# A change to a kernel

A Trainium2 kernel in Tile. Each change is traced through the code before it is run; then its result is given, and at the end why.

## The inputs

From the reference program:

~~~python
D_MODEL = 1024
BATCH = 1
SEQ = 512
DEPTH = 2
CHUNK = 64
SB_HEADS = 4
SB_HEAD_DIM = 64
SB_BLOCK = 128
GDN_HEADS = 4
GDN_HEAD_DIM = 128
GDN_CONV = 4
SC_WIDTH = 256
SC_CONV = 3
D_FF = 2816
PLE_DIM = 256
LN_EPS = 1e-5
NORM_EPS = 1e-6
ALPHA = (2 * DEPTH) ** 0.25
BETA = (8 * DEPTH) ** -0.25
SB_WIDTH = SB_HEADS * SB_HEAD_DIM
GDN_WIDTH = GDN_HEADS * GDN_HEAD_DIM
MIX_WIDTH = SB_WIDTH + GDN_WIDTH + SC_WIDTH
OFF_SB = 3 * SB_WIDTH
OFF_GDN_QKV = OFF_SB + 3 * GDN_WIDTH
OFF_GDN_Z = OFF_GDN_QKV + GDN_WIDTH
OFF_GDN_A = OFF_GDN_Z + GDN_HEADS
OFF_GDN_B = OFF_GDN_A + GDN_HEADS
IN_COLS = OFF_GDN_B + 3 * SC_WIDTH
kernel_name = 'hybrid_streaming_encoder_block'
_drawn_inputs = setup_inputs
def setup_inputs(seed: int = 0) -> dict:
    key = jax.random.key(seed)
    ks = jax.random.split(key, 16)
    def nrm(k, shape, scale):
        return scale * jax.random.normal(k, shape, jnp.float32)
    dt = jnp.exp(jax.random.uniform(ks[9], (DEPTH, GDN_HEADS), jnp.float32,
                                    math.log(1e-3), math.log(1e-1)))
    return {
        'x': nrm(ks[0], (BATCH, SEQ, D_MODEL), 1.0),
        'p': nrm(ks[1], (DEPTH, BATCH, SEQ, PLE_DIM), 1.0),
        'ln_g': 1.0 + nrm(ks[2], (DEPTH, 4, D_MODEL), 0.02),
        'ln_b': nrm(ks[3], (DEPTH, 4, D_MODEL), 0.02),
        'ffn_w_in': nrm(ks[4], (DEPTH, 2, D_MODEL, 2 * D_FF), D_MODEL ** -0.5),
        'ffn_w_out': nrm(ks[5], (DEPTH, 2, D_FF, D_MODEL), BETA * D_FF ** -0.5),
        'mix_w_in': nrm(ks[6], (DEPTH, D_MODEL, IN_COLS), D_MODEL ** -0.5),
        'gdn_conv_w': nrm(ks[7], (DEPTH, GDN_CONV, 3 * GDN_WIDTH), GDN_CONV ** -0.5),
        'gdn_a_log': jnp.log(jax.random.uniform(ks[8], (DEPTH, GDN_HEADS), jnp.float32, 1.0, 16.0)),
        'gdn_dt_bias': jnp.log(jnp.expm1(dt)),
        'gdn_norm_w': 1.0 + nrm(ks[10], (DEPTH, GDN_HEAD_DIM), 0.02),
        'sc_conv_w': nrm(ks[11], (DEPTH, SC_CONV, SC_WIDTH), SC_CONV ** -0.5),
        'mix_w_out': nrm(ks[12], (DEPTH, MIX_WIDTH, D_MODEL), BETA * MIX_WIDTH ** -0.5),
        'ple_w_proj': nrm(ks[13], (DEPTH, PLE_DIM, D_MODEL), BETA * PLE_DIM ** -0.5),
        'ple_w_gate': nrm(ks[14], (DEPTH, D_MODEL, D_MODEL), D_MODEL ** -0.5),
        'ple_b_gate': nrm(ks[15], (DEPTH, D_MODEL), 0.02),
    }
def setup_inputs(seed=0):
    import zlib
    import numpy as np
    out = dict(_drawn_inputs(seed))
    spreads = {}
    factors = {'gdn_norm_w': 8.0, 'ple_b_gate': 8.0}
    for name, (base, spread) in spreads.items():
        noise = np.random.default_rng([zlib.crc32(name.encode()), seed]).standard_normal(out[name].shape)
        drawn = base * np.exp(spread * noise) if base else spread * noise
        out[name] = __import__('jax').numpy.asarray(drawn.astype(out[name].dtype))
    for name, factor in factors.items():
        out[name] = (out[name] * factor).astype(out[name].dtype)
    return out
~~~

## The kernel

This version passes the check below. Parts that the changes do not touch are left out, as marked.

~~~python
import math
from contextlib import ExitStack
import concourse.bass as bass
import concourse.tile as tile
from concourse import mybir
from concourse.masks import make_identity
from concourse._compat import with_exitstack
F16 = mybir.dt.float16
F32 = mybir.dt.float32
BF16 = mybir.dt.bfloat16
AF = mybir.ActivationFunctionType
ALU = mybir.AluOpType
PSUM = bass.MemoryType.PSUM
NOSYNC = mybir.DependencyInfo(mybir.DependencyClass.NoSync, mybir.DependencyReason.SCHED_ONLY)
P = 128
D = 1024
KD = D // P
S = 512
NT = S // P
# ... lines 20 to 24 left out
NORM_EPS = 1e-6
WS = 256.0
IWS = 1.0 / WS
class Block:
    def __init__(self, ctx, tc, ins, out):
        self.tc, self.nc, self.ins, self.out = tc, tc.nc, ins, out
        nc = self.nc
        pool = lambda name, **k: ctx.enter_context(tc.tile_pool(name=name, **k))
        self.const = pool("const", bufs=1)
        self.act = pool("act", bufs=1)
        self.rawp = pool("rawp", bufs=3)
        self.w2 = pool("w2", bufs=4)
        self.tmp = pool("tmp", bufs=6)
        self.small = pool("small", bufs=4)
        self.dram = pool("dram", bufs=2, space=bass.MemoryType.DRAM)
        self.psa = pool("psa", bufs=2, space=PSUM)
        self.psb = pool("psb", bufs=3, space=PSUM)
        self.psc = pool("psc", bufs=3, space=PSUM)
        self.pending, self.block_sums, self.put = [], [], 0
        self.constants()
    def bank(self, name, shape=(P, 512)):
        return self.psb.tile(list(shape), F32, name=name, tag="psb")
    def bank2(self, name, shape=(P, 512)):
        return self.psc.tile(list(shape), F32, name=name, tag="psc")
    def acc(self, name):
        return self.psa.tile([P, 512], F32, name=name, tag="psa")
    def t2(self, name, shape=(P, 512), dt=F32):
        return self.tmp.tile(list(shape), dt, name=name, tag="t2")
    def constants(self):
        nc, const = self.nc, self.const
        self.ident = const.tile([P, P], F32, name="ident")
        make_identity(nc, self.ident)
        self.mhalf = const.tile([P, 16], F32, name="mhalf")
        nc.gpsimd.memset(self.mhalf, -0.5)
        self.ones = const.tile([P, 1], F32, name="ones")
        nc.gpsimd.memset(self.ones, 1.0)
        def select(t, pattern, op, base, mult, fill=0.0):
            nc.gpsimd.affine_select(
                t, t, pattern=pattern, compare_op=op, fill=fill, base=base, channel_multiplier=mult
            )
        self.uin = const.tile([P, 2, 64], F32, name="uin")
        nc.gpsimd.memset(self.uin, 1.0)
        select(self.uin, [[64, 2], [1, 64]], ALU.is_ge, 0, -1)
        select(self.uin, [[-64, 2], [0, 64]], ALU.is_ge, 0, 1)
        self.lst = const.tile([P, 2, 64], F32, name="lst")
# ... lines 70 to 78 stand in the diff
            nc.gpsimd.memset(self.sel[64 * c : 64 * c + 64, c], 1.0)
        self.m1 = const.tile([P, 64], F32, name="m1")
        nc.vector.tensor_tensor(self.m1, self.uin[:, 0], self.uin[:, 1], op=ALU.add)
        self.upper = const.tile([P, 64], F32, name="upper")
        nc.vector.tensor_scalar(self.upper, self.m1, 1e30, None, op0=ALU.mult)
        self.lower = const.tile([P, 64], F32, name="lower")
        nc.vector.tensor_scalar(self.lower, self.m1, 1e30, -1e30, op0=ALU.mult, op1=ALU.add)
        self.chunk1 = const.tile([P, P], F32, name="chunk1")
        nc.vector.tensor_tensor(
            self.chunk1, self.uin.rearrange("p a b -> p (a b)"),
            self.lst.rearrange("p a b -> p (a b)"), op=ALU.add,
        )
        big = self.t2("masks", (P, 2, 4, 16))
        self.mask16 = const.tile([P, 64], F32, name="mask16")
        self.mask32 = const.tile([P, 64], F32, name="mask32")
        nc.gpsimd.memset(big, 1.0)
        select(big, [[-64, 2], [-16, 4], [0, 16]], ALU.is_ge, -16, 1)
        select(big, [[64, 2], [16, 4], [0, 16]], ALU.is_ge, 31, -1)
        nc.gpsimd.memset(big[:, :, 1::2], 0.0)
        nc.vector.tensor_tensor(
            self.mask16.rearrange("p (a b) -> p a b", b=16), big[:, 0], big[:, 1], op=ALU.add
        )
        big = self.t2("masks", (P, 2, 64))
# ... lines 102 to 105 left out
        nc.vector.tensor_tensor(self.mask32, big[:, 0], big[:, 1], op=ALU.add)
        self.later = const.tile([P, P], BF16, name="later")
        nc.gpsimd.memset(self.later, 0.0)
        select(self.later, [[1, P]], ALU.is_gt, 0, -1, fill=-1e30)
        self.identb = const.tile([P, P], BF16, name="identb")
        nc.vector.tensor_copy(self.identb, self.ident)
        self.ntri = const.tile([P, P], F16, name="ntri")
        nc.gpsimd.memset(self.ntri, -1.0)
        select(self.ntri, [[-1, P]], ALU.is_ge, 0, 1)
        self.nones = const.tile([P, P], F16, name="nones")
        nc.gpsimd.memset(self.nones, -1.0)
    def split(self, w, raw):
        for c in range(2):
            cs = slice(c * 1024, (c + 1) * 1024)
            self.split_part(w[:, 0, cs], w[:, 1, cs], raw[:, cs])
    def split_part(self, hi, lo, raw):
        return (
            self.nc.scalar.activation(hi, raw, AF.Copy, scale=WS),
# ... lines 124 to 127 left out
    def load_cols(self, src, c0, pool=None):
        raw = self.rawp.tile([P, 2048], F32, name="raw", tag="raw")
        self.nc.sync.dma_start(
            raw.rearrange("p (k f) -> p k f", k=KD),
            src[:, c0 : c0 + 256].rearrange("(k p) f -> p k f", p=P),
# ... lines 133 to 136 left out
    def load_rows(self, src, k, pool=None):
        raw = self.rawp.tile([P, 2048], F32, name="raw", tag="raw")
        self.loaded = self.nc.sync.dma_start(
            raw.rearrange("p (k f) -> p k f", k=2),
            src[k * P : (k + 2) * P, :].rearrange("(k p) f -> p k f", p=P),
        )
        w = (pool or self.w2).tile([P, 2, 2048], F16, name="w", tag="w")
        self.split(w, raw)
        return w.rearrange("p h (k f) -> p h k f", k=2)
    def ln_consts(self, i, j, pool, tag=None, after=None, **k):
        gb = pool.tile([P, 2, D], F32, name="ln_gb", tag=tag or "ln_gb", **k)
        g, b = gb[:, 0], gb[:, 1]
        dma = self.nc.sync.dma_start(g, self.ins["ln_g"][i, j : j + 1, :].to_broadcast([P, D]))
        self.nc.sync.dma_start(b, self.ins["ln_b"][i, j : j + 1, :].to_broadcast([P, D]))
# ... lines 151 to 153 left out
    def layer_norm(self, t, y, gb, last=False):
# ... lines 155 to 162 left out
        nc.vector.tensor_scalar(rs[:, 0:1], mv[:, 1:2], LN_EPS / ALPHA**2, None, op0=ALU.add)
        nc.gpsimd.tensor_tensor(rs[:, 1:2], rs[:, 0:1], self.mhalf[:, 0:1], op=ALU.pow)
        halves = [y[:, h * 512 : (h + 1) * 512] for h in range(2)]
        for h, yh in enumerate(halves):
# ... lines 167 to 169 left out
        for h, yh in enumerate(halves):
            nc.vector.scalar_tensor_tensor(
                yh, yh, rs[:, 1:2], b[:, h * 512 : (h + 1) * 512], op0=ALU.mult, op1=ALU.add
# ... lines 173 to 177 left out
        if not last:
            self.pending.append((self.xT, t, y, self.next_sums))
# ... lines 180 to 183 left out
    def to_T(self, xT, t, y, sums):
        nc = self.nc
        banks = []
        for h in range(2):
            ps = self.bank("ps_t", (P, 4, P))
            for k in range(4):
                c = h * 512 + k * P
                nc.tensor.transpose(ps[:, k], y[:, c : c + P], self.ident)
            hi, lo = (xT[:, q, 4 * h : 4 * h + 4, t * P : (t + 1) * P] for q in range(2))
            self.turned = (
                nc.scalar.activation(hi, ps, AF.Copy),
# ... lines 195 to 224 left out
    def ffn(self, i, f, j, last=False):
        nc = self.nc
        w_in, w_out = self.ins["ffn_w_in"][i, f], self.ins["ffn_w_out"][i, f]
        xT, x = self.xT, self.x
        xS = self.act.tile([P, 2, 4, 4, 2 * P], F16, name="xS", tag="xT", bufs=2)
        self.xT = self.act.tile([P, 2, KD, S], F16, name="xT", tag="xT", bufs=2)
        groups = [(0, 4), (4, 10), (10, 16), (16, MF)]
        with ExitStack() as ctx:
            pool = lambda name, bufs: ctx.enter_context(
                self.tc.tile_pool(name=name, bufs=bufs, reuse_waits="tile")
# ... lines 235 to 327 left out
            def step(new, old):
# ... lines 329 to 341 left out
                if new is not None:
                    C = self.acc("pC")[:, : 2 * P].rearrange("p (a c) -> p a c", a=2)
# ... lines 344 to 368 left out
    def load_quad(self, w_in, m):
# ... lines 370 to 385 left out
        def rest():
            for to, a, b in ((6, 0, 4), (4, 4, 5), (2, 0, 4), (3, 1, 2)):
                nc.vector.tensor_tensor(f[:, to], f[:, a], f[:, b], op=ALU.add)
            split(slice(4, 7), slice(2, 4))
        split(slice(0, 2))
        return w, rest
    def out_proj(self, t, aT, wo, n, scale):
        for h in range(2):
# ... lines 394 to 403 left out
            self.nc.vector.scalar_tensor_tensor(xs, po, scale, xs, op0=ALU.mult, op1=ALU.add)
    def ple(self, i, j, last=False):
        nc, ins, x, xT = self.nc, self.ins, self.x, self.xT
        self.xT = self.act.tile([P, 2, KD, S], F16, name="xT", tag="xT", bufs=2)
        with self.tc.tile_pool(name="ple", bufs=1, reuse_waits="tile") as pool, \
                self.tc.tile_pool(name="w1", bufs=5, reuse_waits="tile") as self.w1:
            pr = [self.t2("pr", (P, 2, 256)) for _ in range(2)]
            for h in range(2):
                nc.sync.dma_start(
                    pr[h], ins["p"][i, 0, 256 * h : 256 * h + 256].rearrange("(t p) e -> p t e", p=P)
                )
            wg = [self.load_rows(ins["ple_w_gate"][i], k, self.w1) for k in range(0, KD, 2)]
            wp = self.load_rows(ins["ple_w_proj"][i], 0, self.w1)
            bg = pool.tile([P, D], F32, name="bg")
            self.after(nc.sync.dma_start(bg, ins["ple_b_gate"][i : i + 1, :].to_broadcast([P, D])), self.loaded)
            gb = self.ln_consts(i, j, pool)
            pT = pool.tile([P, 2, 2, S], F16, name="pT")
            for t in range(NT):
                ts = slice(t * P, (t + 1) * P)
                pgs = [self.acc("pgate") for _ in range(2)]
                for h in range(2):
                    hs = slice(h * 512, (h + 1) * 512)
                    for m in range(KD):
                        self.mm3(
                            pgs[h], [xT[:, q, m, ts] for q in range(2)],
                            [wg[m // 2][:, q, m % 2, hs] for q in range(2)], m == 0, m == KD - 1,
                        )
                if t == 0:
                    for c in range(2):
                        ps = self.bank2("ps_p", (P, NT, P))
                        for tt in range(NT):
                            nc.tensor.transpose(
                                ps[:, tt], pr[tt // 2][:, tt % 2, c * P : (c + 1) * P], self.ident
                            )
                        hi = pT[:, 0, c].rearrange("p (t q) -> p t q", t=NT)
                        nc.scalar.activation(hi, ps, AF.Copy)
# ... lines 440 to 444 left out
                for h in range(2):
                    hs = slice(h * 512, (h + 1) * 512)
                    gt = self.t2("gate")
                    nc.vector.scalar_tensor_tensor(
                        gt, pgs[h], IWS, bg[:, hs], op0=ALU.mult, op1=ALU.add
                    )
                    nc.scalar.activation(gt, gt, AF.Sigmoid)
                    pp = self.bank2("pp")
                    for m in range(2):
                        self.mm3(
                            pp, [pT[:, q, m, ts] for q in range(2)],
                            [wp[:, q, m, hs] for q in range(2)], m == 0, m == 1,
# ... lines 457 to 460 left out
                    nc.vector.tensor_tensor(x[:, t, hs], x[:, t, hs], gt, op=ALU.add)
                self.layer_norm(t, x[:, t], gb, last)
    def mix(self, i, j, last=False):
        with self.tc.tile_pool(name="w1", bufs=5, reuse_waits="tile") as self.w1, \
                self.tc.tile_pool(name="mix", bufs=1, reuse_waits="tile") as pool:
            self.mix_body(i, j, last, pool)
    def after(self, later, earlier):
        self.tc.add_manual_dep(later.ins, earlier.ins.name, NOSYNC, reason="engine order")
    def silu(self, out, a, scale=1.0):
        self.silu_end = self.nc.scalar.activation(out, a, AF.Silu, scale=scale)
        self.after(self.silu_end, self.tables_end)
    def proj_T(self, w, xT, c, name):
        ps = self.acc(name)
        for k in range(KD):
            self.mm3(
                ps, [w[:, h, k, c * P : (c + 1) * P] for h in range(2)],
                [xT[:, h, k] for h in range(2)], k == 0, k == KD - 1,
            )
        return ps
    def mix_body(self, i, j, last, pool):
# ... lines 481 to 495 stand in the diff
        nc.sync.dma_start(raw, w_in[:, 512:768].rearrange("(k p) f -> p k f", p=P))
        wvab = self.rawp.tile([P, 2, KD, 264], F16, name="wvab", tag="raw")
        for k in (slice(0, 4), slice(4, 8)):
            self.split_part(wvab[:, 0, k, :256], wvab[:, 1, k, :256], raw[:, k])
        self.split_part(wvab[:, 0, :, 256:], wvab[:, 1, :, 256:], rab)
        ps = self.bank2("ps_rows", (P, 64))
        nc.tensor.transpose(ps[:, :55], rows, self.ident[:55, :55])
# ... lines 503 to 509 stand in the diff
        nc.vector.tensor_scalar(nega, nega, -1.0, None, op0=ALU.mult)
        sbv = pool.tile([P, NT, 256], F32, name="sbv")
        ab = pool.tile([P, NT, 8], F32, name="ab")
        for t in range(NT):
            if t == 3:
                self.flush()
            ts = slice(t * P, (t + 1) * P)
            pv = self.acc("pv")
            for k in range(KD):
                self.mm3(pv[:, :264], [xT[:, h, k, ts] for h in range(2)],
# ... lines 520 to 550 stand in the diff
        gc = pool.tile([P, G16], F32, name="gc")
        nc.vector.tensor_copy(gc, pe[:, 0])
        for a in range(2):
            a8 = slice(8 * a, 8 * a + 8)
            gm, d = self.t2("gm", (P, 8, C)), self.t2("gd", (P, 8, C))
            cols = lambda v, n: v.rearrange("p (a b) -> p a b", b=n).to_broadcast([P, 8, C])
            nc.vector.tensor_tensor(gm, cols(g16[:, a8], 1), cols(self.m1, C), op=ALU.mult)
            pl = self.bank("pl", (P, 8, C))
            nc.tensor.matmul(pl, self.chunk1, gm, start=True, stop=True)
            nc.vector.tensor_tensor(d, pl, cols(gc[:, a8], 1), op=ALU.subtract)
            nc.vector.tensor_tensor(gm, d, cols(self.upper, C), op=ALU.max)
            nc.scalar.activation(E[:, a8], gm, AF.Exp, scale=-1.0)
# ... lines 563 to 575 stand in the diff
            nc.scalar.activation(a, ps, AF.Copy, scale=w(3))
            for tap in (2, 1, 0):
                d = 3 - tap
                nc.vector.scalar_tensor_tensor(
                    a[:, d:], ps[:, : S - d], w(tap), a[:, d:], op0=ALU.mult, op1=ALU.add
                )
            return a
# ... lines 583 to 607 stand in the diff
        nc.vector.reciprocal(rk[:, 0], ssk)
        nc.vector.scalar_tensor_tensor(
# ... lines 610 to 637 stand in the diff
        dm = self.dram.tile([8, 16, 16, 16], F32, name="dm")
        for b in range(8):
            nc.sync.dma_start(
                dm[b].rearrange("g r j -> r g j"),
                M[16 * b : 16 * b + 16, :, 16 * (b % 4) : 16 * (b % 4) + 16],
            )
        mb = self.t2("mb", (P, 16, 16))
        nc.sync.dma_start(mb, dm.rearrange("b g r j -> (b g) r j"))
        X = self.t2("X", (P, 2, 16, 16))
        pr = self.t2("prod", (P, 16, 16))
        nc.gpsimd.memset(X[:, 0], 0.0)
        nc.gpsimd.memset(X[:, 0].rearrange("p i j -> p (i j)")[:, ::17], 1.0)
        for r in range(1, 16):
            nc.vector.tensor_tensor(
                pr[:, :r, :r], mb[:, r : r + 1, :r].to_broadcast([P, r, r]),
                X[:, 0, :r, :r].rearrange("p j c -> p c j"), op=ALU.mult,
            )
            nc.vector.tensor_reduce(
                X[:, 0, r, :r], pr[:, :r, :r], axis=mybir.AxisListType.X, op=ALU.add
            )
        nc.vector.tensor_copy(X[:, 1], X[:, 0].rearrange("p i j -> p j i"))
        dx = self.dram.tile([8, 2, 16, 16, 16], F32, name="dx")
        for u in range(2):
            nc.sync.dma_start(dx[:, u].rearrange("b g r j -> b g (r j)"), X[:, u])
        TU = self.rawp.tile([P, 2, G16, C], F32, name="TU", tag="raw")
# ... lines 663 to 672 left out
        qs = pool.tile([P, H, S], F16, name="qs", tag="m4", bufs=4)
        ks = pool.tile([P, H, S], F16, name="ks", tag="m4", bufs=4)
        kl = self.t2("kl", (P, 2, S), F16)
        rows_of = lambda e: slice(64 * e, 64 * e + 64)
        for hp in range(2):
            ps = self.proj_T(wq, xT, hp, "psb")
            for e in range(2):
                own, other, h = rows_of(e), rows_of(1 - e), 2 * hp + e
                nc.scalar.activation(qs[own, h], ps[own], AF.Copy, scale=0.125 * IWS)
# ... lines 682 to 684 left out
        for hp in range(2):
            ps = self.proj_T(wk, xT, hp, "psb")
            for e in range(2):
                own, other, h = rows_of(e), rows_of(1 - e), 2 * hp + e
                nc.scalar.activation(ks[own, h], ps[own], AF.Copy, scale=IWS)
                nc.vector.tensor_copy(ks[other, h], ks[own, h])
                nc.vector.scalar_tensor_tensor(
                    kl[own, hp], ps[own], IWS, ks[own, h], op0=ALU.mult, op1=ALU.subtract
                )
        mT = self.act.tile([P, 2, KD, S], F16, name="mT", tag="xT", bufs=2)
        hlb = self.w1.tile([P, 4, 2, 512], F16, name="hl", tag="w")
        pav, hls = [None] * 2, [[None] * NT for _ in range(H)]
        for n_u, (h, kts) in enumerate(((0, (2, 3)), (0, (1,)), (1, (2, 3)), (0, (0,)), (1, (1,)), (2, (2, 3)),
                       (1, (0,)), (2, (1,)), (3, (2, 3)), (2, (0,)), (3, (1,)), (3, (0,)))):
            hp, e = divmod(h, 2)
            es = slice(64 * e, 64 * e + 64)
            off = {k: 256 * (k == 3) for k in kts}
            n = 512 if kts == (0,) else 384
            zb = self.bank2("zb")[:, :n]
            zt = {k: zb[:, off[k] : off[k] + S - k * P] for k in kts}
            for k in kts:
                kc = slice(k * P, (k + 1) * P)
                nc.tensor.matmul(
                    zt[k], ks[:, h, kc], qs[:, h, k * P :],
                    start=k == kts[0], stop=False, skip_group_check=True,
                )
                nc.tensor.matmul(
                    zt[k], kl[es, hp, kc], qs[es, h, k * P :], start=False, stop=False,
# ... lines 713 to 718 left out
            l = pool.tile([P, 512], F32, name="sp", tag="cv", bufs=5)[:, :n]
            nc.vector.tensor_scalar(l, zb, 40.0, None, op0=ALU.min)
            self.after(nc.scalar.activation(l, l, AF.Exp), tables)
            nc.scalar.activation(l, l, AF.Ln, bias=1.0)
            nc.vector.tensor_tensor(l, zb, l, op=ALU.max)
            pair = hlb[:, n_u % 4]
            nc.scalar.activation(pair[:, 0, :n], l, AF.Copy)
            nc.vector.tensor_tensor(pair[:, 1, :n], l, pair[:, 0, :n], op=ALU.subtract)
            for k in kts:
                hls[h][k] = pair[:, :, off[k] : off[k] + S - k * P]
# ... lines 729 to 737 left out
            self.tables_end = nc.scalar.activation(at, zb, AF.Exp)
            if e == 0 and kts[0] == 2:
                pav[hp] = self.bank2("pav")
            for k in kts:
                a0 = at[:, off[k] : off[k] + S - k * P]
                nc.tensor.matmul(
                    pav[hp][es, k * P :], sbv[:, k, 64 * h : 64 * h + 64], a0,
                    start=k == 2, stop=k == 0, skip_group_check=True,
                )
            if e == 1 and kts == (0,):
                nc.scalar.activation(mT[:, 0, hp], pav[hp], AF.Copy)
                nc.vector.tensor_tensor(mT[:, 1, hp], pav[hp], mT[:, 0, hp], op=ALU.subtract)
        wh, wc, wb = ahead[2:] + [self.load_cols(w_in, OFF_SC)]
        hb, a = ([self.t2(n) for _ in range(2)] for n in ("hb", "sca"))
        for c in range(2):
            nc.scalar.activation(hb[c], self.proj_T(wh, xT, c, "psh"), AF.Copy, scale=IWS)
        for c in range(2):
            nc.vector.scalar_tensor_tensor(
                hb[c], self.proj_T(wc, xT, c, "psc"), IWS, hb[c], op0=ALU.mult, op1=ALU.mult
            )
            w = lambda tap: cw[:, 48 + 2 * tap + c : 49 + 2 * tap + c]
            nc.vector.tensor_scalar(a[c], hb[c], w(2), None, op0=ALU.mult)
            for tap in (1, 0):
                d = 2 - tap
                nc.vector.scalar_tensor_tensor(
                    a[c][:, d:], hb[c][:, : S - d], w(tap), a[c][:, d:], op0=ALU.mult, op1=ALU.add
                )
        for c in range(2):
            nc.vector.scalar_tensor_tensor(
                a[c], self.proj_T(wb, xT, c, "psbb"), IWS, a[c], op0=ALU.mult, op1=ALU.mult
            )
            nc.scalar.activation(mT[:, 0, 6 + c], a[c], AF.Copy)
            nc.vector.tensor_tensor(mT[:, 1, 6 + c], a[c], mT[:, 0, 6 + c], op=ALU.subtract)
        T, U = ([TU[:, u, 8 * a : 8 * a + 8] for a in range(2)] for u in range(2))
        Ms = pool.tile([P, G16, C], F32, name="Ms", tag="m4", bufs=4)
        nc.gpsimd.tensor_tensor(
            Ms, M, self.mask16.rearrange("p (a b) -> p a b", a=1).to_broadcast([P, G16, C]),
            op=ALU.mult,
        )
        nc.gpsimd.tensor_tensor(
            M, M, self.mask32.rearrange("p (a b) -> p a b", a=1).to_broadcast([P, G16, C]),
            op=ALU.mult,
        )
        def blocks(lhs, rhs, name):
            ps = self.bank(name, (P, 8, C))
            for n in range(8):
                for c in range(2):
                    cs = slice(64 * c, 64 * c + 64)
                    nc.tensor.matmul(
                        ps[cs, n], lhs[cs, n], rhs[cs, n], start=True, stop=True
                    )
            return ps
        Q = pool.tile([P, G16, C], F32, name="Q", tag="m4", bufs=4)
        def levels():
            for step, Mx in enumerate((Ms, M)):
                for a in range(2):
                    a8 = slice(8 * a, 8 * a + 8)
                    nc.scalar.activation(Q[:, a8], blocks(Mx[:, a8], U[a], "pq"), AF.Copy)
                    yield
                    pu = blocks(T[a], Q[:, a8], "pu")
                    if step == 0:
                        pt = blocks(Q[:, a8], T[a], "ptt")
                    nc.vector.tensor_tensor(U[a], U[a], pu, op=ALU.add)
                    if step == 0:
                        nc.vector.tensor_tensor(T[a], T[a], pt, op=ALU.add)
                    yield
                if step == 0:
                    yield
# ... lines 806 to 856 stand in the diff
            w = self.load_cols(w_in, OFF_Z + 256 * hp)
# ... lines 858 to 947 stand in the diff
                    gate(n // 2 - 1)
            gate(NT - 1)
        wo = [self.load_rows(ins["mix_w_out"][i], k, self.w1) for k in range(0, KD, 2)]
        gb = self.ln_consts(i, j, self.w2, tag="w", after=self.loaded)
        self.xT = self.act.tile([P, 2, KD, S], F16, name="xT", tag="xT", bufs=2)
        for t in range(NT):
            self.out_proj(t, lambda q, m: mT[:, q, m], wo, KD, IWS / ALPHA)
            self.flush()
            self.layer_norm(t, x[:, t], gb, last)
    def load_x(self):
        self.xT = self.act.tile([P, 2, KD, S], F16, name="xT", tag="xT", bufs=2)
        self.x = self.act.tile([P, NT, D], F32, name="x_tok")
        self.start = True
        for t in range(NT - 1):
            self.load_tile(self.xT, t)
        self.flush()
    def load_tile(self, xT, t):
        self.nc.sync.dma_start(self.x[:, t], self.ins["x"][0, t * P : (t + 1) * P, :])
        self.pending.append((xT, t, self.x[:, t], True))
    def load_start(self, w_in, xT):
        self.start = False
        raws = [self.rawp.tile([P, KD, 256], F32, name="raw", tag="raw") for _ in range(2)]
        ws = [self.w2.tile([P, 2, KD, 256], F16, name="w", tag="w") for _ in range(2)]
        for c in range(2):
            cs = slice(c * P, (c + 1) * P)
            for raw, w, c0 in zip(raws, ws, (0, DFF)):
# ... lines 974 to 977 left out
                for k in (slice(0, 4), slice(4, 8)):
# ... lines 979 to 981 left out
            if c == 0:
                self.load_tile(xT, NT - 1)
        return ws
@with_exitstack
def encoder_block(ctx: ExitStack, tc: tile.TileContext, ins, out, stages="fmfp", layers=range(DEPTH)):
    k = Block(ctx, tc, ins, out)
    n = [(i, j, s) for i in layers for j, s in enumerate(stages)]
# ... lines 989 to 998 left out
_INS = ["x", "p", "ln_g", "ln_b", "ffn_w_in", "ffn_w_out", "mix_w_in", "gdn_conv_w", "gdn_a_log",
        "gdn_dt_bias", "gdn_norm_w", "sc_conv_w", "mix_w_out", "ple_w_proj", "ple_w_gate", "ple_b_gate"]
# ... lines 1001 to 1015 left out
~~~

## The check

Each version is built for the chip and then run in the instruction-level simulator with its race detector on. The run must end, and the outputs must be finite and agree with the reference within bounds. A version can fail by a data race, a semaphore race, a deadlock, NaN or inf, wrong values, a read of memory that it has not written, or a refusal by the build. The simulator fills memory that was never written with NaN and refuses most reads of bytes that still belong to an earlier tile. Tile gives a tile its slot at its first write; tiles of one tag take their slots in the order in which the code first writes them, while other ready work may be reordered; a deadlock over slots is found when the kernel is built.

## Change 1, to the kernel above

~~~diff
--- before.py
+++ after.py
@@ -70,9 +70,6 @@
         nc.gpsimd.memset(self.lst, 1.0)
         select(self.lst, [[-64, 2], [-1, 64]], ALU.is_gt, 0, 1)
         select(self.lst, [[64, 2], [0, 64]], ALU.is_ge, 63, -1)
-        self.usw = const.tile([P, 2, 64], F32, name="usw")
-        nc.vector.tensor_copy(self.usw[:, 0], self.uin[:, 1])
-        nc.vector.tensor_copy(self.usw[:, 1], self.uin[:, 0])
         self.sel = const.tile([P, 2, P], F32, name="sel")
         nc.gpsimd.memset(self.sel, 0.0)
         for c in range(2):
@@ -481,15 +478,20 @@
         nc, ins, xT, x = self.nc, self.ins, self.xT, self.x
         sm = self.small
         w_in = ins["mix_w_in"][i]
-        H, C, G16 = 4, 64, NT * 4
+        H, C, NC, G16 = 4, 64, 2 * NT, NT * 4
+        halves = [slice(64 * e, 64 * e + 64) for e in range(2)]
+        heads = [(hp, e) for hp in range(2) for e in range(2)]
         OFF_Q, OFF_K, OFF_V, OFF_Z, OFF_AB, OFF_SC = 768, 1280, 1792, 2304, 2816, 2824
         rows = self.t2("rows", (55, P))
         nc.sync.dma_start(rows[0:48], ins["gdn_conv_w"][i].rearrange("t (c p) -> (t c) p", p=P))
         nc.sync.dma_start(rows[48:54], ins["sc_conv_w"][i].rearrange("t (c p) -> (t c) p", p=P))
         nc.sync.dma_start(rows[54:55], ins["gdn_norm_w"][i : i + 1, :])
-        hd = sm.tile([P, 2, H], F32, name="hd", bufs=1)
-        nc.sync.dma_start(hd[:, 0], ins["gdn_a_log"][i : i + 1, :].to_broadcast([P, H]))
-        nc.sync.dma_start(hd[:, 1], ins["gdn_dt_bias"][i : i + 1, :].to_broadcast([P, H]))
+        hd = sm.tile([P, 2, 2], F32, name="hd", bufs=1)
+        for e in range(2):
+            for n, name in enumerate(("gdn_a_log", "gdn_dt_bias")):
+                nc.sync.dma_start(
+                    hd[halves[e], n], ins[name][i : i + 1, e::2].to_broadcast([64, 2])
+                )
         rab = sm.tile([P, KD, 8], F32, name="rab", bufs=1)
         nc.sync.dma_start(rab, w_in[:, OFF_AB : OFF_AB + 8].rearrange("(k p) f -> p k f", p=P))
         raw = self.rawp.tile([P, KD, 256], F32, name="raw", tag="raw")
@@ -503,7 +505,7 @@
         cw = pool.tile([P, 64], F32, name="cw")
         nc.vector.tensor_scalar(cw[:, 0:48], ps[:, 0:48], IWS, None, op0=ALU.mult)
         nc.vector.tensor_copy(cw[:, 48:55], ps[:, 48:55])
-        nega = pool.tile([P, H], F32, name="nega")
+        nega = pool.tile([P, 2], F32, name="nega")
         tables = nc.scalar.preload_act_table_set("natural_log_exp_and_others")
         self.after(tables, self.ffn_end)
         self.after(nc.scalar.activation(nega, hd[:, 0], AF.Exp), tables)
@@ -520,31 +522,37 @@
                          [wvab[:, h, k] for h in range(2)], k == 0, k == KD - 1)
             nc.vector.tensor_scalar(ab[:, t], pv[:, 256:264], IWS, None, op0=ALU.mult)
             nc.scalar.activation(sbv[:, t], pv[:, :256], AF.Copy, scale=IWS)
-        g = pool.tile([P, NT, H], F32, name="g")
-        beta = pool.tile([P, NT, H], F32, name="beta")
-        sp = sm.tile([P, NT, H], F32, name="spa")
+        pab = self.bank("pab", (P, NT, 2, 4))
+        for c in range(2):
+            for e in range(2):
+                nc.tensor.matmul(
+                    pab[halves[e], :, c], self.ident[:, halves[c]], ab[:, :, e::2],
+                    start=True, stop=True,
+                )
+        pab = pab.rearrange("p t c m -> p (t c) m")
+        g = pool.tile([P, NC, 2], F32, name="g")
+        beta = pool.tile([P, NC, 2], F32, name="beta")
+        sp = sm.tile([P, NC, 2], F32, name="spa")
         nc.vector.tensor_tensor(
-            g, ab[:, :, 0:4], hd[:, 1:2].to_broadcast([P, NT, H]), op=ALU.add
+            g, pab[:, :, 0:2], hd[:, 1:2].to_broadcast([P, NC, 2]), op=ALU.add
         )
         nc.scalar.activation(sp, g, AF.Abs)
         nc.scalar.activation(sp, sp, AF.Exp, scale=-1.0)
         nc.scalar.activation(sp, sp, AF.Ln, bias=1.0)
         nc.vector.scalar_tensor_tensor(g, g, 0.0, sp, op0=ALU.max, op1=ALU.add)
         nc.vector.tensor_tensor(
-            g, g, nega.rearrange("p (a h) -> p a h", a=1).to_broadcast([P, NT, H]), op=ALU.mult
-        )
-        nc.scalar.activation(beta, ab[:, :, 4:8], AF.Exp, scale=-1.0)
+            g, g, nega.rearrange("p (a h) -> p a h", a=1).to_broadcast([P, NC, 2]), op=ALU.mult
+        )
+        nc.scalar.activation(beta, pab[:, :, 2:4], AF.Exp, scale=-1.0)
         nc.vector.tensor_scalar(beta, beta, 1.0, None, op0=ALU.add)
         nc.vector.reciprocal(beta, beta)
-        g16 = g.rearrange("p t h -> p (t h)")
-        b16 = beta.rearrange("p t h -> p (t h)")
-        pe = self.bank("pe", (P, 5, G16))
+        g16 = g.rearrange("p n h -> p (n h)")
+        pe = self.bank("pe", (P, 4, G16))
         nc.tensor.matmul(pe[:, 0], self.uin, g16, start=True, stop=True)
-        nc.tensor.matmul(pe[:, 1], self.usw, g16, start=True, stop=True)
-        nc.tensor.matmul(pe[:, 2], self.lst, g16, start=True, stop=True)
-        for c in range(2):
-            nc.tensor.matmul(pe[:, 3 + c], self.sel[:, c], g16, start=True, stop=True)
-        eg = pool.tile([P, 5, G16], F32, name="eg")
+        nc.tensor.matmul(pe[:, 1], self.lst, g16, start=True, stop=True)
+        for e in range(2):
+            nc.tensor.matmul(pe[:, 2 + e], self.sel[:, e], g16, start=True, stop=True)
+        eg = pool.tile([P, 4, G16], F32, name="eg")
         nc.scalar.activation(eg, pe, AF.Exp)
         E = pool.tile([P, G16, C], F32, name="E")
         ET = pool.tile([P, G16, C], F32, name="ET")
@@ -563,13 +571,13 @@
             nc.vector.tensor_tensor(d, d, cols(self.lower, C), op=ALU.min)
             self.tables_end = nc.scalar.activation(ET[:, a8], d, AF.Exp)
         kq2 = [
-            self.w2.tile([P, 2, NT, 4, C], F32, name="kq", tag="w") for _ in range(2)
+            self.w2.tile([P, 2, NC, 2, C], F32, name="kq", tag="w") for _ in range(2)
         ]
         kq = [kq2[h // 2][:, h % 2] for h in range(H)]
-        bv = self.w2.tile([P, NT, H, P], F32, name="bv", tag="w")
-        kdec = self.w2.tile([P, NT, H, P], F32, name="kdec", tag="w")
-        ssk = pool.tile([P, NT, H], F32, name="ssk")
-        rk = pool.tile([P, 4, NT, H], F32, name="rk")
+        bv = self.w2.tile([P, NC, 2, P], F32, name="bv", tag="w")
+        kdec = self.w2.tile([P, NC, 2, P], F32, name="kdec", tag="w")
+        ssk = pool.tile([P, NC, 2], F32, name="ssk")
+        rk = pool.tile([P, 4, NC, 2], F32, name="rk")
         def conv(ps, c):
             a = pool.tile([P, S], F32, name="conv", tag="cv", bufs=5)
             w = lambda tap: cw[:, tap * 12 + c : tap * 12 + c + 1]
@@ -583,25 +591,30 @@
         def bc(cols, n=P):
             m = cols.shape[-1]
             return cols.rearrange("p (m a) -> p m a", a=1).to_broadcast([P, m, n])
+        def turn(src, name):
+            pts = [self.bank(name, (P, 4, P)) for _ in range(2)]
+            for n in range(NC):
+                for e in range(2):
+                    nc.tensor.matmul(
+                        pts[n // 4][halves[e], n % 4], src(e, n), self.ident, start=True, stop=True
+                    )
+            return [(pt, slice(4 * b, 4 * b + 4)) for b, pt in enumerate(pts)]
+        def chunks(v):
+            return v.rearrange("p (n c) -> p n c", c=C)
         for hp in range(2):
             w = self.load_cols(w_in, OFF_K + 256 * hp)
             for e in range(2):
                 h = 2 * hp + e
                 a = conv(self.proj_T(w, xT, e, "pk"), 4 + h)
-                self.silu(a, a)
-                nc.vector.tensor_copy(
-                    kq[h][:, :, 0::3, :], a.rearrange("p (t s c) -> p t s c", t=NT, s=2)
-                )
-                pt = self.bank("pkt", (P, NT, P))
-                for t in range(NT):
-                    nc.tensor.transpose(pt[:, t], a[:, t * P : (t + 1) * P], self.ident)
-                sq = self.t2("sq", (P, NT, P))
+                self.silu(kq[h][:, :, 0], chunks(a))
+            for pt, ns in turn(lambda e, n: kq[2 * hp + e][:, n, 0], "pkt"):
+                sq = self.t2("sq", (P, 4, P))
                 nc.scalar.activation(sq, pt, AF.Square)
                 nc.vector.tensor_reduce(
-                    ssk[:, :, h], sq, axis=mybir.AxisListType.X, op=ALU.add
+                    ssk[:, ns, hp], sq, axis=mybir.AxisListType.X, op=ALU.add
                 )
                 nc.vector.tensor_tensor(
-                    kdec[:, :, h], pt, bc(eg[:, 2].rearrange("p (t h) -> p t h", h=H)[:, :, h]),
+                    kdec[:, ns, hp], pt, bc(eg[:, 1].rearrange("p (n h) -> p n h", h=2)[:, ns, hp]),
                     op=ALU.mult,
                 )
         nc.vector.tensor_scalar(ssk, ssk, NORM_EPS, None, op0=ALU.add)
@@ -610,28 +623,25 @@
             rk[:, 2], rk[:, 0], -1.0, beta, op0=ALU.mult, op1=ALU.mult
         )
         nc.vector.tensor_tensor(
-            rk[:, 3], rk[:, 2], eg[:, 0].rearrange("p (t h) -> p t h", h=H), op=ALU.mult
+            rk[:, 3], rk[:, 2], eg[:, 0].rearrange("p (n h) -> p n h", h=2), op=ALU.mult
         )
         nc.gpsimd.tensor_tensor(
-            rk[:, 1], ssk, self.mhalf.rearrange("p (t h) -> p t h", h=H), op=ALU.pow
+            rk[:, 1], ssk, self.mhalf.rearrange("p (n h) -> p n h", h=2), op=ALU.pow
         )
         nc.gpsimd.tensor_tensor(rk[:, 1], rk[:, 1], beta, op=ALU.mult)
-        cneg = rk[:, 3].rearrange("p t h -> p (t h)")
-        nb2 = rk[:, 2].rearrange("p t h -> p (t h)")
+        cneg = rk[:, 3].rearrange("p n h -> p (n h)")
+        nb2 = rk[:, 2].rearrange("p n h -> p (n h)")
         M = E
         for a in range(2):
             a8 = slice(8 * a, 8 * a + 8)
-            pm = self.bank("pm", (P, 2, H, C))
-            for t in range(2):
-                for h in range(H):
-                    for c in range(2):
-                        ks = kq[h][:, 2 * a + t, 3 * c]
-                        nc.tensor.matmul(
-                            pm[64 * c : 64 * c + 64, t, h], ks, ks, start=True, stop=True
-                        )
+            pm = self.bank("pm", (P, 4, 2, C))
+            for n in range(4):
+                for hp, e in heads:
+                    ks = kq[2 * hp + e][:, 4 * a + n, 0]
+                    nc.tensor.matmul(pm[halves[e], n, hp], ks, ks, start=True, stop=True)
             nc.vector.tensor_tensor(M[:, a8], M[:, a8], bc(nb2[:, a8], C), op=ALU.mult)
             nc.vector.tensor_tensor(
-                M[:, a8], M[:, a8], pm.rearrange("p t h c -> p (t h) c"), op=ALU.mult
+                M[:, a8], M[:, a8], pm.rearrange("p n h c -> p (n h) c"), op=ALU.mult
             )
         ahead = [self.load_cols(w_in, c) for c in (0, 256, OFF_SC + 512, OFF_SC + 256)]
         wq, wk = ahead[:2]
@@ -806,51 +816,41 @@
         level = levels()
         for hp in range(2):
             w = self.load_cols(w_in, OFF_V + 256 * hp)
+            pair = []
             for e in range(2):
-                h = 2 * hp + e
                 next(level, None)
-                a = conv(self.proj_T(w, xT, e, "pvv"), 8 + h)
+                a = conv(self.proj_T(w, xT, e, "pvv"), 8 + 2 * hp + e)
                 self.silu(a, a)
-                pt = self.bank("pvt", (P, NT, P))
-                for t in range(NT):
-                    nc.tensor.transpose(pt[:, t], a[:, t * P : (t + 1) * P], self.ident)
-                nc.vector.tensor_tensor(bv[:, :, h], pt, bc(rk[:, 1, :, h]), op=ALU.mult)
-        ssq = pool.tile([P, NT, H], F32, name="ssq")
+                pair.append(chunks(a))
+            for pt, ns in turn(lambda e, n: pair[e][:, n], "pvt"):
+                nc.vector.tensor_tensor(bv[:, ns, hp], pt, bc(rk[:, 1, ns, hp]), op=ALU.mult)
+        ssq = pool.tile([P, NC, 2], F32, name="ssq")
         for hp in range(2):
             w = self.load_cols(w_in, OFF_Q + 256 * hp)
             for e in range(2):
                 h = 2 * hp + e
                 next(level, None)
                 a = conv(self.proj_T(w, xT, e, "pqq"), h)
-                self.silu(kq[h][:, :, 1:3, :], a.rearrange("p (t s c) -> p t s c", t=NT, s=2))
-                pt = self.bank("pqt", (P, NT, P))
-                for t in range(NT):
-                    nc.tensor.transpose(
-                        pt[:, t], kq[h][:, t, 1:3].rearrange("p s c -> p (s c)"), self.ident
-                    )
-                sq = self.t2("sq", (P, NT, P))
+                self.silu(kq[h][:, :, 1], chunks(a))
+            for pt, ns in turn(lambda e, n: kq[2 * hp + e][:, n, 1], "pqt"):
+                sq = self.t2("sq", (P, 4, P))
                 nc.scalar.activation(sq, pt, AF.Square)
-                nc.vector.tensor_reduce(ssq[:, :, h], sq, axis=mybir.AxisListType.X, op=ALU.add)
-        qeps = pool.tile([P, NT, H], F32, name="qeps")
-        for c in range(2):
-            nc.vector.tensor_scalar(
-                qeps[64 - 64 * c : 128 - 64 * c], ssq[64 * c : 64 * c + 64], NORM_EPS,
-                P * NORM_EPS, op0=ALU.add, op1=ALU.mult,
-            )
+                nc.vector.tensor_reduce(
+                    ssq[:, ns, hp], sq, axis=mybir.AxisListType.X, op=ALU.add
+                )
+        qeps = pool.tile([P, NC, 2], F32, name="qeps")
+        nc.vector.tensor_scalar(qeps, ssq, NORM_EPS, P * NORM_EPS, op0=ALU.add, op1=ALU.mult)
         list(level)
         QK = ET
         for a in range(2):
             a8 = slice(8 * a, 8 * a + 8)
-            pm = self.bank("pqk", (P, 2, H, C))
-            for t in range(2):
-                for h in range(H):
-                    for c in range(2):
-                        nc.tensor.matmul(
-                            pm[64 * c : 64 * c + 64, t, h], kq[h][:, 2 * a + t, 3 * c],
-                            kq[h][:, 2 * a + t, 1 + c], start=True, stop=True,
-                        )
+            pm = self.bank("pqk", (P, 4, 2, C))
+            for n in range(4):
+                for hp, e in heads:
+                    k, q = (kq[2 * hp + e][:, 4 * a + n, s] for s in range(2))
+                    nc.tensor.matmul(pm[halves[e], n, hp], k, q, start=True, stop=True)
             nc.vector.tensor_tensor(
-                QK[:, a8], QK[:, a8], pm.rearrange("p t h c -> p (t h) c"), op=ALU.mult
+                QK[:, a8], QK[:, a8], pm.rearrange("p n h c -> p (n h) c"), op=ALU.mult
             )
         zT = self.w1.tile([P, H, S], F32, name="zT", tag="w")
         for hp in range(2):
@@ -858,90 +858,99 @@
             for e in range(2):
                 self.silu(zT[:, 2 * hp + e], self.proj_T(w, xT, e, "pz"), scale=IWS)
         St, outs = None, {}
-        def chunk(t, c):
+        def chunk(n):
             nonlocal St
+            t, c = divmod(n, 2)
             if c == 0:
-                outs[t] = pool.tile([P, H, P], F32, name="o", tag="cv", bufs=5)
-            o = outs[t]
-            hs, os_ = slice(64 * c, 64 * c + 64), slice(64 - 64 * c, 128 - 64 * c)
-            first, final = t == 0 and c == 0, t == NT - 1 and c == 1
+                outs[t] = pool.tile([P, 2, 2, P], F32, name="o", tag="cv", bufs=5)
+            o = outs[t][:, c]
+            first, final = n == 0, n == NC - 1
+            col = lambda v, hp: v[:, 2 * n + hp : 2 * n + hp + 1]
             if first:
-                r2 = bv[:, t]
+                r2 = bv[:, n]
             else:
-                pks = self.bank("pks", (P, H, P))
-                r2 = pool.tile([P, H, P], F32, name="r2", tag="cv", bufs=5)
-                for h in range(H):
-                    nc.tensor.matmul(
-                        pks[:, h], kq[h][:, t, 2 * c : 2 * c + 2], St[:, h], start=True, stop=True
-                    )
-                for h in range(H):
+                pks = self.bank("pks", (P, 2, 2, P))
+                r2 = pool.tile([P, 2, P], F32, name="r2", tag="cv", bufs=5)
+                for s in range(2):
+                    for hp, e in heads:
+                        h = 2 * hp + e
+                        nc.tensor.matmul(
+                            pks[halves[e], s, hp], kq[h][:, n, s], St[:, h], start=True, stop=True
+                        )
+                for hp in range(2):
                     nc.vector.scalar_tensor_tensor(
-                        r2[hs, h], pks[hs, h], cneg[hs, 4 * t + h : 4 * t + h + 1],
-                        bv[hs, t, h], op0=ALU.mult, op1=ALU.add,
-                    )
-            pvo = self.bank("pvo", (P, H, P))
-            vn = pool.tile([P, H, P], F32, name="vn", tag="cv", bufs=5)
-            for h in range(H):
+                        r2[:, hp], pks[:, 0, hp], col(cneg, hp), bv[:, n, hp],
+                        op0=ALU.mult, op1=ALU.add,
+                    )
+            pvo = self.bank("pvo", (P, 2, 2, P))
+            vn = pool.tile([P, 2, P], F32, name="vn", tag="cv", bufs=5)
+            for hp, e in heads:
+                es = halves[e]
                 nc.tensor.matmul(
-                    pvo[hs, h], U[t // 2][hs, 4 * (t % 2) + h], r2[hs, h], start=True, stop=True
-                )
-            nc.scalar.activation(vn[hs], pvo[hs], AF.Copy)
+                    pvo[es, 0, hp], U[n // 4][es, 2 * (n % 4) + hp], r2[es, hp],
+                    start=True, stop=True,
+                )
+            nc.scalar.activation(vn, pvo[:, 0], AF.Copy)
             if not final:
                 pst = self.bank("pst", (P, H, P))
                 Sn = pool.tile([P, H, P], F32, name="St", tag="St", bufs=2)
-                for h in range(H):
-                    nc.tensor.matmul(pst[:, h], kdec[hs, t, h], vn[hs, h], start=True, stop=True)
+                for hp, e in heads:
+                    es = halves[e]
+                    nc.tensor.matmul(
+                        pst[:, 2 * hp + e], kdec[es, n, hp], vn[es, hp], start=True, stop=True
+                    )
                 if first:
                     nc.vector.tensor_copy(Sn, pst)
                 else:
-                    for h in range(H):
+                    for hp, e in heads:
+                        h = 2 * hp + e
                         nc.vector.scalar_tensor_tensor(
-                            Sn[:, h], St[:, h], eg[:, 3 + c, 4 * t + h : 4 * t + h + 1],
-                            pst[:, h], op0=ALU.mult, op1=ALU.add,
+                            Sn[:, h], St[:, h], col(eg[:, 2 + e], hp), pst[:, h],
+                            op0=ALU.mult, op1=ALU.add,
                         )
                 St = Sn
-            for h in range(H):
+            for hp, e in heads:
+                es = halves[e]
                 nc.tensor.matmul(
-                    pvo[os_, h], QK[hs, 4 * t + h], vn[hs, h], start=True, stop=True
+                    pvo[es, 1, hp], QK[es, 2 * n + hp], vn[es, hp], start=True, stop=True
                 )
             if first:
-                nc.vector.tensor_copy(o[os_], pvo[os_])
+                nc.vector.tensor_copy(o, pvo[:, 1])
             else:
-                for h in range(H):
+                for hp in range(2):
                     nc.scalar.activation(
-                        o[os_, h], pks[os_, h], AF.Copy,
-                        scale=eg[os_, 1, 4 * t + h : 4 * t + h + 1],
-                    )
-                nc.vector.tensor_tensor(o[os_], o[os_], pvo[os_], op=ALU.add)
+                        o[:, hp], pks[:, 1, hp], AF.Copy, scale=col(eg[:, 0], hp)
+                    )
+                nc.vector.tensor_tensor(o, o, pvo[:, 1], op=ALU.add)
         squares = {}
         def norm(t):
-            o = outs[t]
+            o = outs[t].rearrange("p c h d -> p (c h) d")
             sq = squares[t] = pool.tile([P, H, P], F32, name="sqo", tag="cv", bufs=5)
             nc.scalar.activation(sq, o, AF.Square)
             ss = sm.tile([P, 2, H], F32, name="sso")
             nc.vector.tensor_reduce(ss[:, 0], sq, axis=mybir.AxisListType.X, op=ALU.add)
             nc.vector.scalar_tensor_tensor(
-                ss[:, 0], ss[:, 0], 1.0 / P, qeps[:, t], op0=ALU.mult, op1=ALU.add
+                ss[:, 0], ss[:, 0], 1.0 / P,
+                qeps[:, 2 * t : 2 * t + 2].rearrange("p c h -> p (c h)"), op0=ALU.mult, op1=ALU.add
             )
             nc.gpsimd.tensor_tensor(ss[:, 1], ss[:, 0], self.mhalf[:, :H], op=ALU.pow)
             nc.vector.tensor_tensor(o, o, bc(ss[:, 1]), op=ALU.mult)
         def gate(t):
             o, sq = outs[t], squares[t]
-            pt = self.bank("pot", (P, H, 2, C))
-            for h in range(H):
-                nc.tensor.transpose(pt[:, h], o[:, h], self.ident)
-            om = sq.rearrange("p h (c k) -> p h c k", c=2)
+            pt = self.bank("pot", (P, 2, 2, 2, C))
             for c in range(2):
-                nc.vector.scalar_tensor_tensor(
-                    om[:, :, c], pt[:, :, 1 - c], cw[:, 54:55],
-                    zT[:, :, t * P + 64 * c : t * P + 64 * c + 64], op0=ALU.mult, op1=ALU.mult,
-                )
+                for hp in range(2):
+                    nc.tensor.transpose(pt[:, hp, :, c], o[:, c, hp], self.ident)
+            nc.vector.scalar_tensor_tensor(
+                sq, pt.rearrange("p h e c k -> p (h e) (c k)"), cw[:, 54:55],
+                zT[:, :, t * P : (t + 1) * P], op0=ALU.mult, op1=ALU.mult,
+            )
             hi, lo = (mT[:, q, 2:6, t * P : (t + 1) * P] for q in range(2))
             nc.scalar.activation(hi, sq, AF.Copy)
             nc.vector.tensor_tensor(lo, sq, hi, op=ALU.subtract)
         with self.tc.high_priority(offset=2000):
             for n in range(2 * NT):
-                chunk(n // 2, n % 2)
+                chunk(n)
                 if n % 2:
                     norm(n // 2)
                 elif n:
~~~

### Trace

1. Hunks in order.
- `usw` removed from `const`.
- `NC`, `halves`, `heads` added; `hd` becomes [P,2,2], loaded by four DMAs from `[i:i+1, e::2]`.
- `nega` becomes [P,2].
- New PSUM tile `pab` (tag psb); `g`, `beta`, `sp` become [P,8,2]; `pe`, `eg` go from 5 to 4 slices.
- `kq2`, `bv`, `kdec` (tag w), `ssk`, `rk` reshaped.
- `turn` replaces transposes by identity matmuls into two psb tiles; k path.
- `rk` views; `pm` [P,4,2,C].
- v path, q path, `qeps`, `pqk`.
- `chunk(n)`, `norm`, `gate` rewritten: partition half now means head parity e.

2. The `hd` loads. The source `ins[name][i : i + 1, e::2]` has a last dimension of step 2 and count 2, broadcast to 64 partitions. The Trainium skill, "DMA: Bandwidth & Descriptors", states that a strided last dimension lowers to one descriptor per element and advises rearranging. That describes a working, slow transfer: 128 elements per DMA. Does the builder refuse such a pattern? The Trainium skill does not say; this stays open. Values: `hd[half e, n, hp]` is head 2hp+e, and all four quarters are written.

3. `pab`. Shape [P,4,2,4] fp32 is 128 bytes, one bank. `ab[:, :, e::2]` picks columns e, e+2, 4+e, 6+e: a for heads e, e+2, then b for the same heads. `ident[:, halves[c]]` selects tokens 64c..64c+63. So `pab[half e, t, c, 0:2]` is a and `2:4` is b. Both operands start at partition 0 with 128 rows; only the output half differs. `start=True` clears bits, not data, and nothing accumulates. Four matmuls cover the tile. Readers: a vector add and a scalar Exp on one bank, ordered by Tile's same-bank tracking. `g16` column is 2n+hp.

4. `pe`. `uin` is nonzero for p ≤ column within one half, `lst` for p > column within one half, so both sums stay inside one head's chunk. `sel[:, e]` sums half e over its 64 tokens and spreads to all partitions: the chunk's total decay for head 2hp+e. `col(eg[:, 2 + e], hp)` reads exactly that. `eg[:, 1]` is now the `lst` term, used for `kdec`; `eg[:, 0]` replaces the swapped term for `o`, which now lands in the same half. No printed line still names `usw`.

5. Sizes. `kq2`: 2·8·2·64·4 = 8192 bytes; `bv`, `kdec`: 8·2·128·4 = 8192; unchanged. The cv tiles `r2`, `vn` shrink. PSUM tiles `pks`, `pvo`, `pst`, `pot` are each 2048 bytes.

6. `turn`. `src(e, n)` is [128, 64] as stationary operand; the output [64,128] goes to `pts[n//4][halves[e], n%4]`. n=0..3 fill `pts[0]`, n=4..7 fill `pts[1]`. All use the full 128 rows, so one row tile. Two psb slots of three are held and the readers depend on these matmuls and on earlier work. In the v loop the second `next(level)` finishes its `pu`/`ptt` readers before `turn`, so no slot cycle forms. `pair` holds two cv slots of five. `kq[h][:, :, 0]` is written by `silu` before `pm`; slice 1 before `pqk` and `pks`.

7. `pm`, `pqk`. Operands `kq[...][:, 4a+n, s]` span partitions 0..127; outputs differ by column tile. Column order (n h) matches `nb2[:, a8]`. The unchanged `dm` path is indexed by partition block and 16 groups and keeps its meaning; lines 663 to 672 are left out.

8. `chunk(0)`. `r2 = bv[:, 0]`. `pvo[es, 0, hp]` takes `U[0][es, hp]` and `r2[es, hp]`: e=0 uses rows 0..63 and writes partitions 0..63, e=1 uses rows 64..127 and writes partitions 64..127. Same bank, different quadrants; `blocks` has this form, and the Trainium skill, "PSUM — Partial Sum Buffer", names bank × quadrant as the measured unit of collision. `vn` is fully written from `pvo[:, 0]`.

9. `pst` in `chunk(0)`. The line is `nc.tensor.matmul(pst[:, 2 * hp + e], kdec[es, n, hp], vn[es, hp], ...)`. Order of `heads`:
- (0,0): rows 0..63, output `pst[:, 0]`, bytes 0..511, partitions 0..127.
- (0,1): rows 64..127, output `pst[:, 1]`, bytes 512..1023, partitions 0..127.
- (1,0): rows 0..63, `pst[:, 2]`.
- (1,1): rows 64..127, `pst[:, 3]`.

Do two row tiles write one bank × quadrant with nothing between them? `kdec[es, n, hp]` is [64,128], so every output covers all four quadrants, and `pst` is one 2 KiB bank. The row tile comes from the operands' start partition, 0 or 64, and it alternates. The same PSUM page states that different row tiles may not access one bank at once, that software must synchronise them, and that two such writes into one bank × quadrant raised the collision error or gave wrong sums. Tile gives two TensorE instructions queue order only, which does not cover row tiles. All four wait on the same `vn` copy, so they issue back to back. The old code used `kdec[hs, t, h]` with one `hs` for all four heads, a single row tile per `pst`. The conflict is new, and it recurs for n=0..6; n=7 is `final` and skips `pst`.

10. Rest of `chunk`. For n=3: t=1, c=1, `U[0][es, 6+hp]`, `col` index 6+hp. For n=7: `U[1][es, 6+hp]`, column 14+hp. `pks[half e, 0, hp]` is k·S, `pks[half e, 1, hp]` is q·S, full-row operands. `pvo[es, 1, hp]` keeps row half and output half equal. `o` is fully written for each c. Indices agree.

11. cv slots (5). n=0: `o0`, `vn`. n=1: `r2`, `vn`, then `sqo0`. n=2: `o1`, `r2`, `vn` with `o0` and `sqo0` live until `gate(0)`: five, with earlier `r2`/`vn` released. It fits.

12. `norm`, `gate`. `qeps[:, 2t:2t+2]` as (c h) matches `o` as (c h), in the same half. The transpose of `o[:, c, hp]` gives columns (e, k), written to `pt[:, hp, :, c]`, a [P,2,64] strided fp32 output; `(h e)` is head 2hp+e and `(c k)` the token, matching `zT`. The shape [P,2,64] against a 128-column result has a precedent of kind in `pt[:, h]` before; acceptance of the stride by the builder is not settled by the printed lines.

13. Weighing. The values trace correctly. Two build-time questions remain possible only: the strided `hd` source and the strided transpose output. The `pst` matmuls write one bank from alternating row tiles on every schedule, starting at `chunk(0)` of layer 0. That PSUM bank conflict is the expected failure; a refusal at build over the strided DMA would come earlier but is not supported by a stated rule.

Verdict before the run: it fails with a data race (chance of passing: 12 in 100).

### Result

The version failed with a data race.

~~~text
PsumBankConflict: PSUM bank conflict (core 0): PE WRITE(pst_5319) and the earlier PE WRITE(pst_5319) both use PSUM bank 4, partitions 0-31, and nothing orders them: the earlier instruction is PE instruction #6690 and engine PE is only synchronized with PE instructions through #6680. PSUM collision: two Tensor Engine matmuls from different row tiles (stationary operands at SBUF partitions 0 and 64, tiling mode 64x128) write the same PSUM bank quadrant (partitions 0-127 and 0-127) without ordering. The PE array runs different row tiles of one tiling mode concurrently; on trn2 this is NRT error 1004 (PSUM_COLLISION) at 4 or more fp32 columns per matmul and silently wrong sums at 1-2 columns.
Prior Instruction I-5321 :  PE Matmult wait:S[Activation_49]>=362 out=[dt.float32@pst_5319_set:[[512, 128], [1, 128]]] in=[dt.float32@vn_5313_set:[[256, 64], [1, 128]], dt.float32@kdec_3720_set:[[2048, 64], [1, 128]]] start_tensor_calc=True stop_tensor_calc=True tile_size=(64, 128) tile_position=(0, 0) 
Current Instruction I-5322 :  PE Matmult out=[dt.float32@pst_5319_set+128:[[512, 128], [1, 128]]] in=[dt.float32@vn_5313_set+16384:[[256, 64], [1, 128]], dt.float32@kdec_3720_set+131072:[[2048, 64], [1, 128]]] start_tensor_calc=True stop_tensor_calc=True tile_size=(64, 128) tile_position=(64, 0) 
~~~

## Trying a fix

Step 9 of the trace found this fault. I-5321, at tile_position (0, 0), is head pair (0,0); I-5322, at (64, 0) and output offset +128, is (0,1). Both write pst_5319 in bank 4. The repair must give each row tile its own PSUM bank.

~~~diff
--- before.py
+++ after.py
@@ -893,18 +893,19 @@
             nc.scalar.activation(vn, pvo[:, 0], AF.Copy)
             if not final:
-                pst = self.bank("pst", (P, H, P))
+                pst = [self.bank2("pst", (P, 2, P)) for _ in range(2)]
                 Sn = pool.tile([P, H, P], F32, name="St", tag="St", bufs=2)
                 for hp, e in heads:
                     es = halves[e]
                     nc.tensor.matmul(
-                        pst[:, 2 * hp + e], kdec[es, n, hp], vn[es, hp], start=True, stop=True
+                        pst[e][:, hp], kdec[es, n, hp], vn[es, hp], start=True, stop=True
                     )
                 if first:
-                    nc.vector.tensor_copy(Sn, pst)
+                    for e in range(2):
+                        nc.vector.tensor_copy(Sn[:, e::2], pst[e])
                 else:
                     for hp, e in heads:
                         h = 2 * hp + e
                         nc.vector.scalar_tensor_tensor(
-                            Sn[:, h], St[:, h], col(eg[:, 2 + e], hp), pst[:, h],
+                            Sn[:, h], St[:, h], col(eg[:, 2 + e], hp), pst[e][:, hp],
                             op0=ALU.mult, op1=ALU.add,
                         )
~~~

Each `pst[e]` receives one row tile only, in its own bank, and a reused slot waits for the vector readers of its last tile. The pair takes two of the three psc slots; psb keeps `pks`, `pvo` and `pot`. `Sn[:, e::2]` restores head order. `pvo` keeps row tiles in separate quadrants. The remaining risks are a psc user in left-out lines and a value fault that the conflict hid; both look small. Chance of passing: 88 in 100.

The patched version passed the check.

The run confirms that with `pst[e]` the build and the check pass; the patched version was not run on a chip. The patch cures the fault and undoes nothing of the change. "The repair must give" is too strong: a wait between the row tiles would also do. "waits for the vector readers" is not the whole: `pav` in psc is also read by the scalar engine. No other printed place needs mending.

## Why change 1 failed

The deciding rule stands in the message and in the Trainium skill, "PSUM — Partial Sum Buffer": different row tiles of one tiling mode may not write one bank × quadrant at once, and software must keep them apart. Before the change one `hs` served all four heads of a `pst`. A chip would be harmed: at 128 fp32 columns per matmul both sources give error 1004 (not run on a chip).

The trace in hindsight. Step 9 decided it and holds. The two doubts of step 13, the `e::2` source of `hd` and the strided output `pt[:, hp, :, c]`, are settled: the failing version was built, and the patched version keeps both lines and passes. Step 7 left the `TU` path resting on left-out lines, and step 11 counted slots in program order without scheduling overlap; the passing run bears both out.

To carry over. When a change of layout makes consecutive matmuls take their operands from different start partitions, such as 0 and 64, list the bank and output partitions of each. If two row tiles of one tiling mode write the same bank and quadrant, queue order on TensorE does not separate them.
